# A change to a kernel

A Trainium2 kernel in Tile. Each change is traced through the code before it is run; then its result is given, and at the end why.

## The reference

~~~python
import jax, jax.numpy as jnp
from jax import lax
import numpy as np
D_MODEL = 1024
BATCH = 1
SEQ = 512
DEPTH = 1
D_MIX = D_MODEL
W_CONV = D_MIX // 2
W_LRU = D_MIX - W_CONV
N_CONV_GROUPS = 8
N_LRU_HEADS = 8
LRU_HEAD_DIM = W_LRU // N_LRU_HEADS
CONV_WIDTH = 31
LRU_CONV_WIDTH = 4
LRU_C = 8.0
D_FF = 2816
FFN_RES_SCALE = 0.5
RMS_EPS = 1e-6
LN_EPS = 1e-5
kernel_name = "macaron_conformer_conv_rglru_hybrid"
def rmsnorm(x, g):
    xf = x.astype(jnp.float32)
    y = xf * lax.rsqrt(jnp.mean(xf * xf, axis=-1, keepdims=True) + RMS_EPS)
    return (y * g.astype(jnp.float32)).astype(x.dtype)
def layernorm(x, g, b):
    xf = x.astype(jnp.float32)
    mu = jnp.mean(xf, axis=-1, keepdims=True)
    xc = xf - mu
    var = jnp.mean(xc * xc, axis=-1, keepdims=True)
    y = xc * lax.rsqrt(var + LN_EPS)
    return (y * g.astype(jnp.float32) + b.astype(jnp.float32)).astype(x.dtype)
def swiglu_ffn(x, w_gate, w_up, w_down):
    return (jax.nn.silu(x @ w_gate) * (x @ w_up)) @ w_down
def causal_depthwise_conv(x, w, b):
    k = w.shape[0]
    c = x.shape[-1]
    out = lax.conv_general_dilated(
        x, w[:, None, :].astype(x.dtype), window_strides=(1,), padding=[(k - 1, 0)],
        dimension_numbers=("NWC", "WIO", "NWC"), feature_group_count=c)
    return out + b.astype(x.dtype)
def block_diag_linear(x, w, b):
    bsz, s, _ = x.shape
    xh = x.reshape(bsz, s, N_LRU_HEADS, LRU_HEAD_DIM)
    y = jnp.einsum("bshi,hij->bshj", xh, w.astype(x.dtype))
    return y.reshape(bsz, s, W_LRU) + b.astype(x.dtype)
def rg_lru(x, w_a, b_a, w_x, b_x, lam):
    xf = x.astype(jnp.float32)
    r = jax.nn.sigmoid(block_diag_linear(x, w_a, b_a).astype(jnp.float32))
    i = jax.nn.sigmoid(block_diag_linear(x, w_x, b_x).astype(jnp.float32))
    log_a = -LRU_C * r * jax.nn.softplus(-lam.astype(jnp.float32))
    a = jnp.exp(log_a)
    mult = jnp.sqrt(-jnp.expm1(2.0 * log_a))
    bterm = mult * (i * xf)
    def combine(lhs, rhs):
        a1, b1 = lhs
        a2, b2 = rhs
        return a1 * a2, a2 * b1 + b2
    _, h = lax.associative_scan(combine, (a, bterm), axis=1)
    return h.astype(x.dtype)
def hybrid_mixer(h, w_in, conv_dw, conv_dw_bias, conv_ln_g, conv_ln_b,
                 lru_conv_w, lru_conv_b, lru_w_a, lru_b_a, lru_w_x, lru_b_x, lru_lambda, w_out):
    z = h @ w_in
    c_val, c_gate, r_x, r_gate = jnp.split(
        z, [W_CONV, 2 * W_CONV, 2 * W_CONV + W_LRU], axis=-1)
    u = c_val * jax.nn.sigmoid(c_gate)
    u = causal_depthwise_conv(u, conv_dw, conv_dw_bias)
    u = jax.nn.silu(layernorm(u, conv_ln_g, conv_ln_b))
    xr = causal_depthwise_conv(r_x, lru_conv_w, lru_conv_b)
    yr = rg_lru(xr, lru_w_a, lru_b_a, lru_w_x, lru_b_x, lru_lambda)
    yr = yr * jax.nn.gelu(r_gate, approximate=True)
    return jnp.concatenate([u, yr], axis=-1) @ w_out
def setup_inputs(seed: int = 0) -> dict:
    key = jax.random.key(seed)
    ks = jax.random.split(key, 32)
    f32 = jnp.float32
    nrm = lambda k, shape, scale: jax.random.normal(k, shape, f32) * scale
    gain = lambda k, n: 1.0 + 0.02 * jax.random.normal(k, (n,), f32)
    d_in = 2 * W_CONV + 2 * W_LRU
    u = jax.random.uniform(ks[20], (W_LRU,), f32, 0.9, 0.999)
    a0 = u ** (1.0 / LRU_C)
    lru_lambda = jnp.log(a0) - jnp.log1p(-a0)
    return {
        "x": jax.random.normal(ks[0], (BATCH, SEQ, D_MODEL), f32),
        "ffn1_norm": gain(ks[1], D_MODEL),
        "ffn1_w_gate": nrm(ks[2], (D_MODEL, D_FF), D_MODEL ** -0.5),
        "ffn1_w_up": nrm(ks[3], (D_MODEL, D_FF), D_MODEL ** -0.5),
        "ffn1_w_down": nrm(ks[4], (D_FF, D_MODEL), D_FF ** -0.5),
        "mix_norm": gain(ks[5], D_MODEL),
        "w_in": nrm(ks[6], (D_MODEL, d_in), D_MODEL ** -0.5),
        "conv_dw": nrm(ks[7], (CONV_WIDTH, W_CONV), CONV_WIDTH ** -0.5),
        "conv_dw_bias": nrm(ks[8], (W_CONV,), 0.02),
        "conv_ln_g": gain(ks[9], W_CONV),
        "conv_ln_b": nrm(ks[10], (W_CONV,), 0.02),
        "lru_conv_w": nrm(ks[11], (LRU_CONV_WIDTH, W_LRU), LRU_CONV_WIDTH ** -0.5),
        "lru_conv_b": nrm(ks[12], (W_LRU,), 0.02),
        "lru_w_a": nrm(ks[13], (N_LRU_HEADS, LRU_HEAD_DIM, LRU_HEAD_DIM), LRU_HEAD_DIM ** -0.5),
        "lru_b_a": nrm(ks[14], (W_LRU,), 0.02),
        "lru_w_x": nrm(ks[15], (N_LRU_HEADS, LRU_HEAD_DIM, LRU_HEAD_DIM), LRU_HEAD_DIM ** -0.5),
        "lru_b_x": nrm(ks[16], (W_LRU,), 0.02),
        "lru_lambda": lru_lambda,
        "w_out": nrm(ks[17], (D_MIX, D_MODEL), D_MIX ** -0.5),
        "ffn2_norm": gain(ks[18], D_MODEL),
        "ffn2_w_gate": nrm(ks[19], (D_MODEL, D_FF), D_MODEL ** -0.5),
        "ffn2_w_up": nrm(ks[21], (D_MODEL, D_FF), D_MODEL ** -0.5),
        "ffn2_w_down": nrm(ks[22], (D_FF, D_MODEL), D_FF ** -0.5),
        "final_norm": gain(ks[23], D_MODEL),
    }
def reference(x, ffn1_norm, ffn1_w_gate, ffn1_w_up, ffn1_w_down, mix_norm, w_in,
              conv_dw, conv_dw_bias, conv_ln_g, conv_ln_b, lru_conv_w, lru_conv_b,
              lru_w_a, lru_b_a, lru_w_x, lru_b_x, lru_lambda, w_out,
              ffn2_norm, ffn2_w_gate, ffn2_w_up, ffn2_w_down, final_norm):
    for _ in range(DEPTH):
        x = x + FFN_RES_SCALE * swiglu_ffn(rmsnorm(x, ffn1_norm), ffn1_w_gate, ffn1_w_up, ffn1_w_down)
        x = x + hybrid_mixer(rmsnorm(x, mix_norm), w_in, conv_dw, conv_dw_bias, conv_ln_g, conv_ln_b,
                             lru_conv_w, lru_conv_b, lru_w_a, lru_b_a, lru_w_x, lru_b_x,
                             lru_lambda, w_out)
        x = x + FFN_RES_SCALE * swiglu_ffn(rmsnorm(x, ffn2_norm), ffn2_w_gate, ffn2_w_up, ffn2_w_down)
    return rmsnorm(x, final_norm)
_drawn_inputs = setup_inputs
def setup_inputs(seed=0):
    import zlib
    import numpy as np
    out = dict(_drawn_inputs(seed))
    spreads = {}
    factors = {'ffn1_norm': 5.973,
     'mix_norm': 4.944,
     'conv_dw_bias': 30.064,
     'conv_ln_g': 50.944,
     'conv_ln_b': 56.488,
     'lru_b_a': 32.127,
     'lru_b_x': 23.253,
     'ffn2_norm': 8.0,
     'final_norm': 8.474,
     'lru_conv_b': 3.748}
    for name, (base, spread) in spreads.items():
        noise = np.random.default_rng([zlib.crc32(name.encode()), seed]).standard_normal(out[name].shape)
        drawn = base * np.exp(spread * noise) if base else spread * noise
        out[name] = __import__('jax').numpy.asarray(drawn.astype(out[name].dtype))
    for name, factor in factors.items():
        out[name] = (out[name] * factor).astype(out[name].dtype)
    return out
~~~

## The kernel

This version passes the check below. Parts that the changes do not touch are left out, as marked.

~~~python
from contextlib import ExitStack
import concourse.bass as bass
import concourse.tile as tile
from concourse import mybir
from concourse.masks import make_identity
from concourse._compat import with_exitstack
F32 = mybir.dt.float32
F32R = mybir.dt.float32r
AF = mybir.ActivationFunctionType
ALU = mybir.AluOpType
P = 128
D = 1024
KT = 8
# ... lines 14 to 26 stand in the diff
PR_LRU = 0
# ... lines 28 to 33 stand in the diff
A, B, ALL = (0, HT), (HT, HT), (0, T)
# ... lines 35 to 45 stand in the diff
    nc = tc.nc
    V, S, G, PE = nc.vector, nc.scalar, nc.gpsimd, nc.tensor
    cp = ctx.enter_context(tc.tile_pool(name="cp", bufs=1))
    wp = ctx.enter_context(tc.tile_pool(name="wp", bufs=4))
    sp = ctx.enter_context(tc.tile_pool(name="sp", bufs=2))
    pb = ctx.enter_context(tc.tile_pool(name="pb", bufs=8, space=bass.MemoryType.PSUM))
    dp = ctx.enter_context(tc.tile_pool(name="dp", bufs=1, space=bass.MemoryType.DRAM))
    uid = [0]
    def nm(s):
        uid[0] += 1
        return f"{s}_{uid[0]}"
    def const(shape, name, dt=F32):
        return cp.tile(shape, dt, name=name, tag=name)
    def bank(name):
        return pb.tile([P, T], F32, name=nm(name), tag="pb")
    def slot(shape, name, dt=F32):
        return sp.tile(shape, dt, name=nm(name), tag="act", bufs=ACT_BUFS)
    def two(name, dt=F32):
        return [slot([P, 2, T], name, dt) for _ in range(2)]
    xt = [const([P, D], f"xt{t}") for t in range(4)]
    neghalf = const([P, 1], "neghalf")
    lneps = const([P, 1], "lneps")
    nsp = const([P, 4], "nsp")
    h_hi = const([P, KT, T], "h_hi", F32R)
    h_lo = const([P, KT, T], "h_lo", F32R)
    ident = const([P, P], "ident")
    ones = const([P, P], "ones")
# ... lines 73 to 81 stand in the diff
    nc.sync.dma_start(xt[1], x[P:2 * P, :])
    def load_gain(i):
        g = sp.tile([P, D], F32, name=nm("gbc"), tag="gbc", bufs=1)
        nc.sync.dma_start(g, gains[i:i + 1, :].broadcast_to([P, D]))
        return g
    clock = {"pe": 0.0, "dve": 0.0, "pool": 0.0}
    chains, convs, pool_convs, sides, done = [], [], [], [], {}
    def dve(us):
        clock["dve"] = max(clock["dve"], clock["pe"] - 3.0) + us
    def step_chains():
        for c in list(chains):
            with tc.high_priority(offset=c[0]):
                if next(c[1], None) is None:
                    chains.remove(c)
    def step_convs():
        while convs and clock["dve"] < clock["pe"]:
            with tc.high_priority(offset=PR_CONV):
                us = next(convs[0], None)
# ... lines 100 to 103 left out
        while pool_convs and clock["pool"] < clock["pe"]:
            clock["pool"] = max(clock["pool"], clock["pe"] - 3.0)
            with tc.high_priority(offset=PR_CONV):
                us = next(pool_convs[0], None)
            if us is None:
                pool_convs.pop(0)
            else:
                clock["pool"] += us
    def step():
        step_chains()
        step_convs()
    def need(key):
        while key not in done:
            assert chains or convs or pool_convs, key
# ... lines 118 to 144 stand in the diff
            for s in u.slabs:
                if s not in first:
                    first[s] = i
                    order.append(s)
                last[s] = i
        put, live, used = [0, 0, 0], 0, 0
        for i, u in enumerate(units):
            while used < len(order) and first[order[used]] <= i:
                used += 1
            for stage in range(3):
                while put[stage] < min(used + AHEAD[stage], len(order)):
                    s = order[put[stage]]
# ... lines 157 to 166 stand in the diff
                        slab_lo(s)
                    put[stage] += 1
# ... lines 169 to 180 stand in the diff
                            sides.remove(g)
            if u.evac is not None:
                u.evac()
    def split_ahead(srcs, kept):
# ... lines 185 to 191 stand in the diff
            G.dma_start(dst[:, 1, :], lo.bitcast(F32))
            yield 1
    def mm_feat(ps, s, t0, n):
        hi = s.hi.rearrange("p (k f) -> p k f", k=KT)
        lo = s.lo.rearrange("p (k f) -> p k f", k=KT)
        for i, (w, h) in enumerate(((hi, h_hi), (hi, h_lo), (lo, h_hi))):
# ... lines 198 to 203 stand in the diff
        ss = sp.tile([P, 2], F32, name=nm("ss"), tag="ss", bufs=4)
        S.activation(xn, xt[t], AF.Square, scale=1.0 / 32.0, accum_out=ss[:, 0:1])
        ins = G.tensor_scalar_add(ss[:, 0:1], ss[:, 0:1], RMS_EPS)
        if not pinned[0]:
            tc.keep_in_program_order(ins)
        G.tensor_tensor(out=ss[:, 1:2], in0=ss[:, 0:1], in1=neghalf, op=ALU.pow)
        return xn, ss
    def norm_scale(t, xs, g):
        xn, ss = xs
        if not isinstance(g, list):
            V.scalar_tensor_tensor(out=xn, in0=xt[t], scalar=ss[:, 1:2], in1=g,
# ... lines 215 to 217 left out
        for oh in range(2):
            sl = slice(oh * 512, (oh + 1) * 512)
            V.scalar_tensor_tensor(out=xn[:, sl], in0=xt[t][:, sl], scalar=ss[:, 1:2],
                                   in1=g[oh], op0=ALU.mult, op1=ALU.mult)
    def transposed(t, xs):
        pts = []
        for hf in range(2):
            pt = bank("ptr").rearrange("p (a b) -> p a b", a=4)
            for k in range(4):
                ins = PE.transpose(pt[:, k, :], xs[0][:, (hf * 4 + k) * P:(hf * 4 + k + 1) * P],
                                   ident)
                if pinned[0]:
                    tc.keep_in_program_order(ins)
            dst = (slice(None), slice(hf * 4, hf * 4 + 4), slice(t * P, (t + 1) * P))
            S.copy(h_hi[dst], pt)
            pts.append((pt, dst))
        return pts
    def transposed_lo(pts):
# ... lines 236 to 242 stand in the diff
        yield 1
        for t, x_ in zip(ts, xs):
# ... lines 245 to 258 stand in the diff
            mm_feat(box[key][:, :n], s, t0, n)
        def gate_out(t0, n):
            box["s"] = sp.tile([P, T], F32, name=nm("sg"), tag="sg", bufs=2)
            S.activation(box["s"][:, :n], box["gate"][:, :n], AF.Silu)
        def up_out(t0, n):
            s, a = box["s"], acts[j]
            V.tensor_mul(s[:, :n], box["up"][:, :n], s[:, :n])
            S.copy(a[:, 0, t0:t0 + n], s[:, :n])
            V.tensor_sub(a[:, 1, t0:t0 + n], s[:, :n], a[:, 0, t0:t0 + n].bitcast(F32))
            dve(0.8 if n == 256 else 1.3)
        out_ = []
        for t0, n in parts:
            us = 5.44 * n / 512
# ... lines 272 to 281 stand in the diff
        PE.matmul(ps, ahi, wlo, start=False, stop=False)
        PE.matmul(ps, alo, whi, start=False, stop=last)
    def add_res(t, oh, ps, scale):
        sl = xt[t][:, oh * 512:(oh + 1) * 512]
        V.scalar_tensor_tensor(out=sl, in0=ps, scalar=scale, in1=sl,
                               op0=ALU.mult, op1=ALU.add)
        dve(0.66)
    def cols(oh):
# ... lines 290 to 296 stand in the diff
                box["ps"] = [bank("pd") for _ in range(4)]
            for j in range(2):
# ... lines 299 to 314 stand in the diff
        def part(k, s, ts):
            if k == 0:
                for t in ts:
                    box[t] = [bank("pd") for _ in range(2)]
# ... lines 319 to 343 stand in the diff
            mm_feat(box[key][:, :n], s, t0, n)
        def gate_out(n):
# ... lines 346 to 352 stand in the diff
                    pool_convs.append(conv_pool(c))
                else:
                    convs.append(conv_dve(c))
        out_ = []
        for t0, n in parts:
            us = 5.44 * n / 512
            out_.append(Unit([sgt], us, lambda t0=t0, n=n: product("g", sgt, t0, n),
                             lambda n=n: gate_out(n)))
            out_.append(Unit([sv], us, lambda t0=t0, n=n: product("v", sv, t0, n),
                             lambda t0=t0, n=n: val_out(t0, n)))
        return out_
    cv, pm = {}, {}
    def conv_out(c):
        return cv.setdefault(c // 2, slot([P, 2, T], "cv"))[:, c % 2, :]
    def channel_sum(key, c, v):
        if key not in pm:
            pm[key] = [bank("pm"), 0]
        ps, n = pm[key]
        PE.matmul(ps, ones, v, start=n == 0, stop=n == 3)
        pm[key][1] += 1
    def conv_done(c):
        channel_sum("mean", c, conv_out(c))
        if pm["mean"][1] == 4:
            chains.append((PR_LN, layernorm()))
# ... lines 377 to 383 stand in the diff
            elif j == 1:
                V.tensor_scalar(out=to, in0=src, scalar1=par(c, P_DW + 1), scalar2=None,
                                op0=ALU.mult)
            else:
                V.scalar_tensor_tensor(out=o if j == TAPS - 2 else to, in0=src,
                                       scalar=par(c, P_DW + j), in1=to,
                                       op0=ALU.mult, op1=ALU.add)
            yield 0.66
        V.tensor_add(o, acc[0], o)
        yield 0.66
        conv_done(c)
    def conv_pool(c):
        acc, o = slot([P, 2, T], "ca"), conv_out(c)
        for j in range(0, TAPS, 2):
# ... lines 398 to 404 stand in the diff
                else:
                    S.activation(to[:, i, :], src, AF.Copy, scale=par(c, P_DW + j + i))
            if j:
                G.tensor_add(acc[:, :n, :], acc[:, :n, :], to[:, :n, :])
                yield 1.25 * n
        G.tensor_add(o, acc[:, 0, :], acc[:, 1, :])
        yield 1.25
        conv_done(c)
    def layernorm():
        mu = pm["mean"][0]
        sq = {}
        yield 1
# ... lines 417 to 430 left out
        hi, lo = two("uhi", F32R), two("ulo", F32R)
        half = [slice(0, HT), slice(HT, T)]
        for i, sl in enumerate(half):
# ... lines 434 to 441 left out
        for i, sl in enumerate(half):
            for c in range(4):
                v, o = conv_out(c)[:, sl], hi[c // 2][:, c % 2, sl]
                V.tensor_sub(lo[c // 2][:, c % 2, sl], v, o.bitcast(F32))
            dve(1.6)
        done["u"] = (hi, lo)
    lr = {}
    def rx_units():
        def product(c, s):
            if c == 0:
                lr["xr"] = two("xr")
            lr[c] = bank("pz")
            mm_feat(lr[c], s, 0, T)
# ... lines 455 to 464 stand in the diff
                chains.append((PR_LRU, lru()))
        out_ = []
        for c in range(4):
            s = Slab(split=ws_in[8 + c])
            out_.append(Unit([s], 5.44, lambda c=c, s=s: product(c, s), lambda c=c: evac(c)))
        return out_
    def rg_units():
        def product(c, s):
            if c == 0:
                lr["gl"] = two("gl")
            lr["g", c] = bank("pz")
            mm_feat(lr["g", c], s, 0, T)
        def evac(c):
            need("roots")
            tc.keep_in_program_order(
                S.activation(lr["gl"][c // 2][:, c % 2, :], lr["g", c], AF.Gelu_apprx_tanh))
            if c == 3:
                done["gl"] = True
        out_ = []
# ... lines 484 to 487 left out
    def lru():
        xr, r, i_, th = lr["xr"], two("r"), two("i"), two("th")
        for c in range(4):
            at = (slice(None), c % 2, slice(None))
# ... lines 492 to 501 left out
        for c in range(4):
            at = (slice(None), c % 2, slice(None))
            S.activation(th[c // 2][at], r[c // 2][at], AF.Tanh, scale=psp[:, c:c + 1])
        for c in range(4):
            at = (slice(None), c % 2, slice(None))
# ... lines 507 to 519 left out
        for _ in range(SCAN_LATER):
            yield 1
        for c in range(4):
            at = (slice(None), c % 2, slice(None))
            pin(V.tensor_tensor_scan(th[c // 2][at], r[c // 2][at], xr[c // 2][at],
                                     0.0, ALU.mult, ALU.add))
            dve(1.2)
        while "gl" not in done or convs:
            yield 1
        hi, lo = two("yhi", F32R), two("ylo", F32R)
        for q in range(2):
            pin(V.tensor_mul(th[q], th[q], lr["gl"][q]))
            S.copy(hi[q], th[q])
            V.tensor_sub(lo[q], th[q], hi[q].bitcast(F32))
            dve(2.4)
# ... lines 535 to 541 stand in the diff
            for t in ts if first else ():
                box[t] = [bank("po") for _ in range(2)]
            for t in ts:
                for oh in halves:
                    for c in cs:
                        at = (slice(None), c % 2, toks(t))
                        mm_tok(box[t][oh], hi[c // 2][at], lo[c // 2][at],
                               slabs[c].hi[:, cols(oh)], slabs[c].lo[:, cols(oh)],
                               first and c == 0, not first and c == 3)
        def fin(t, oh):
            add_res(t, oh, box[t][oh], 1.0)
            if oh:
                after(t)
# ... lines 555 to 558 left out
        out_ = [Unit(sy, 5.44, lambda t=t: part((t,), sy, "y", True)) for t in range(3)]
# ... lines 560 to 566 left out
    def softplus_consts():
        lam = ch[:, :, P_LAM]
        tt = sp.tile([P, 5, 4], F32, name="sc", tag="sc", bufs=1)
# ... lines 570 to 572 left out
        S.activation(e, e, AF.Exp, scale=-1.0)
# ... lines 574 to 581 left out
        V.scalar_tensor_tensor(out=q, in0=q, scalar=1.0, in1=s, op0=ALU.add, op1=ALU.mult)
        V.tensor_scalar_max(na, na, 0.0)
        V.scalar_tensor_tensor(out=q, in0=q, scalar=2.0, in1=na, op0=ALU.mult, op1=ALU.add)
        V.tensor_scalar_mul(psp, q, 8.0)
        V.tensor_scalar_mul(nsp, q, -8.0)
    row1 = sp.tile([1, P], F32, name="row1", tag="sg", bufs=2)
    V.memset(row1, 1.0)
    g1ps = [bank("g1") for _ in range(2)]
    for oh in range(2):
        PE.matmul(g1ps[oh], row1, grow[:, cols(oh)], start=True, stop=True)
    gains_of = {}
    G.memset(neghalf, -0.5)
    make_identity(nc, ident)
# ... lines 595 to 602 stand in the diff
            wv = w.rearrange("(c e) i j -> e i c j", e=2)
            nc.sync.dma_start(bd[0:64, i, :, 0:64], wv[0])
            nc.sync.dma_start(bd[64:128, i, :, 64:128], wv[1])
        softplus_consts()
        gains_of[2] = load_gain(1)
    def gain3():
        gains_of[3] = load_gain(2)
    def then(n):
        return lambda ts: chains.append(
            (PR_NORM, norm_chain(ts, gains_of[n], f"h{n}{ts[0] // 2}")))
    def do(fn):
        return [Unit([], 0.0, fn)]
    def wait(key):
        return do(lambda: need(key))
# ... lines 617 to 666 stand in the diff
    def final_norm(t):
        xn = slot([P, D], "xo")
        ss = sp.tile([P, 4], F32, name=nm("sf"), tag="ss", bufs=4)
        for oh in range(2):
            sl = cols(oh)
            add_res(t, oh, last["ps"][t][oh], 0.5)
            sq = sp.tile([P, 512], F32, name=nm("sqo"), tag="sg", bufs=2)
            S.activation(sq, xt[t][:, sl], AF.Square, scale=1.0 / 32.0,
                         accum_out=ss[:, oh:oh + 1])
            V.tensor_mul(xn[:, sl], xt[t][:, sl], last["g"][:, sl])
        G.tensor_scalar(out=ss[:, 2:3], in0=ss[:, 0:1], scalar1=ss[:, 1:2], scalar2=RMS_EPS,
                        op0=ALU.add, op1=ALU.add)
        G.tensor_tensor(out=ss[:, 3:4], in0=ss[:, 2:3], in1=neghalf, op=ALU.pow)
        for oh in range(2):
            sl = cols(oh)
            if oh == 0:
                V.tensor_scalar_mul(xn[:, sl], xn[:, sl], ss[:, 3:4])
                nc.sync.dma_start(out[t * P:(t + 1) * P, sl], xn[:, sl])
            else:
                S.mul(xn[:, sl], xn[:, sl], ss[:, 3:4])
# ... lines 687 to 697 stand in the diff
def kernel(**inputs):
    import numpy as np
    import concourse.bacc as bacc
    from concourse.bass_utils import run_bass_kernel_spmd
    f = {k: np.asarray(v) for k, v in inputs.items()}
    def feat_slabs(w):
# ... lines 704 to 713 stand in the diff
    chan = np.concatenate(rows, axis=0).reshape(P_N, 4, P).transpose(2, 1, 0)
    arrays = {
        "x": f["x"].reshape(T, D),
        "gains": np.stack([f["ffn1_norm"], f["mix_norm"], f["ffn2_norm"], f["final_norm"]]),
        "w_g1": feat_slabs(f["ffn1_w_gate"]),
        "w_u1": feat_slabs(f["ffn1_w_up"]),
        "w_d1a": down_a(f["ffn1_w_down"]),
        "w_d1b": down_b(f["ffn1_w_down"]),
        "w_in": feat_slabs(f["w_in"]),
        "chan": chan,
        "w_a": f["lru_w_a"],
        "w_x": f["lru_w_x"],
        "w_out": f["w_out"].reshape(8, P, D),
        "w_g2": feat_slabs(f["ffn2_w_gate"]),
        "w_u2": feat_slabs(f["ffn2_w_up"]),
        "w_d2a": down_a(f["ffn2_w_down"]),
# ... lines 730 to 736 stand in the diff
    with tile.TileContext(nc) as tc:
        layer_kernel(tc, *args)
    r = run_bass_kernel_spmd(nc, [arrays], core_ids=[0])
    return r.results[0]["out_0"].reshape(1, T, D)
~~~

## The check

Each version is built for the chip and then run in the instruction-level simulator with its race detector on. The run must end, and the outputs must be finite and agree with the reference within bounds. A version can fail by a data race, a semaphore race, a deadlock, NaN or inf, wrong values, a read of memory that it has not written, or a refusal by the build. The simulator fills memory that was never written with NaN and refuses most reads of bytes that still belong to an earlier tile. Tile gives a tile its slot at its first write; tiles of one tag take their slots in the order in which the code first writes them, while other ready work may be reordered; a deadlock over slots is found when the kernel is built.

## Change 1, to the kernel above

~~~diff
--- before.py
+++ after.py
@@ -14,13 +14,16 @@
 FF = 2816
 FT = 22
 T = 512
-NA = 10
-NB = FT - NA
+HALF = D // 2
+GROUPS = (8, 8, 6)
+NL = GROUPS[2]
 HT = 256
-RAW_BUFS = 3
+RAW_BUFS = 4
 HL_BUFS = 5
-ACT_BUFS = 19
-AHEAD = (5, 3, 2)
+ACT_BUFS = 13
+AHEAD = (8, 4, 3)
+PLAIN = (0, 1, 2, 12, 21)
+ASIDE = 16
 TAPS = 31
 PR_NORM = 800
 PR_CONV = -50
@@ -28,6 +31,8 @@
 PR_LN = 200
 PR_FIRST = 50
 PR_SIDE = -400
+PR_OUT = 300
+PR_COMB = 0
 SCAN_LATER = 5
 RMS_EPS = 1e-6
 LN_EPS = 1e-5
@@ -35,11 +40,15 @@
 (P_DW, P_DWB, P_LNG, P_LNB, P_LW, P_LCB, P_BA, P_BX, P_LAM, P_N) = (
     0, 31, 32, 33, 34, 38, 39, 40, 41, 42)
 class Slab:
-    def __init__(self, src=None, split=None, in_act=False):
-        self.src, self.split, self.in_act = src, split, in_act
+    def __init__(self, src=None, split=None, home=None, off=0):
+        self.src, self.split, self.home, self.off = src, split, home, off
+class Block:
+    home, split = None, None
+    def __init__(self, pair, kind):
+        self.pair, self.kind = pair, kind
 class Unit:
-    def __init__(self, slabs, us, mm, evac=None):
-        self.slabs, self.us, self.mm, self.evac = slabs, us, mm, evac
+    def __init__(self, slabs, us, mm, evac=None, aside=False):
+        self.slabs, self.us, self.mm, self.evac, self.aside = slabs, us, mm, evac, aside
 @with_exitstack
 def layer_kernel(ctx: ExitStack, tc, x, gains, w_g1, w_u1, w_d1a, w_d1b, w_in,
                  chan, w_a, w_x, w_out, w_g2, w_u2, w_d2a, w_d2b, out):
@@ -73,9 +82,9 @@
     ch = const([P, 4, P_N], "ch")
     bd = const([P, 2, 4, P], "bd")
     psp = const([P, 4], "psp")
-    ub = const([P, 4, 30 + T], "ub")
-    rxb = const([P, 4, 3 + T], "rxb")
-    const([P, 8], "even")
+    def shared(i, dt=F32R):
+        n = 34 * 64 if i < 2 else 32 * 64
+        return sp.tile([P, n], dt, name=nm(f"sx{i}"), tag=f"sx{i}", bufs=1)
     nc.sync.dma_start(xt[0], x[0:P, :])
     grow = sp.tile([1, D], F32, name="grow", tag="gbc", bufs=1)
     nc.sync.dma_start(grow, gains[0:1, :])
@@ -118,27 +127,63 @@
             clock["pe"] += 2.0
             step()
         return done[key]
+    def load(src):
+        raw = wp.tile([P, D], F32, name=nm("raw"), tag="raw", bufs=RAW_BUFS)
+        nc.sync.dma_start(raw, src)
+        return raw
+    def hl_tile(off):
+        hl = wp.tile([P, 2 * D + 64], F32R, name=nm("hl"), tag="hl", bufs=HL_BUFS)
+        return hl[:, off:off + 2 * D]
     def slab_load(s):
-        if s.split is None:
-            s.raw = wp.tile([P, D], F32, name=nm("raw"), tag="raw", bufs=RAW_BUFS)
-            nc.sync.dma_start(s.raw, s.src)
+        if isinstance(s, Block):
+            if s.kind == "g":
+                s.pair["g"] = load(s.pair["gate"])
+            elif s.kind == "t12":
+                s.pair["u"] = load(s.pair["up"])
+        elif s.split is None:
+            s.raw = load(s.src)
     def slab_hi(s):
-        if s.in_act:
-            s.hi, s.lo = slot([P, D], "whi", F32R), slot([P, D], "wlo", F32R)
+        if isinstance(s, Block):
+            block_hi(s)
+            return
+        if s.home is not None:
+            s.hi, s.lo = s.home()
         else:
-            hl = wp.tile([P, 2, D], F32R, name=nm("hl"), tag="hl", bufs=HL_BUFS)
-            s.hi, s.lo = hl[:, 0, :], hl[:, 1, :]
+            hl = hl_tile(s.off)
+            s.hi, s.lo = hl[:, 0:D], hl[:, D:2 * D]
         if s.split is None:
             S.copy(s.hi, s.raw)
-        elif s.in_act:
+        elif s.home is not None:
             nc.sync.dma_start(s.hi.bitcast(F32), s.split[:, 0, :])
             nc.sync.dma_start(s.lo.bitcast(F32), s.split[:, 1, :])
         else:
-            nc.sync.dma_start(hl.bitcast(F32), s.split)
+            nc.sync.dma_start(hl.bitcast(F32).rearrange("p (s d) -> p s d", s=2), s.split)
     def slab_lo(s):
         if s.split is None:
             V.tensor_sub(s.lo, s.raw, s.hi.bitcast(F32))
             dve(1.15)
+    def block_hi(s):
+        p = s.pair
+        b11, b21 = p["g"][:, 0:HALF], p["g"][:, HALF:D]
+        b12, b22 = p["u"][:, 0:HALF], p["u"][:, HALF:D]
+        if s.kind in ("t12", "t34"):
+            t = wp.tile([P, D], F32, name=nm("tt"), tag="tt", bufs=2)
+            a, b = t[:, 0:HALF], t[:, HALF:D]
+            if s.kind == "t12":
+                p["t2"] = b
+                V.tensor_sub(a, b12, b11)
+                V.tensor_sub(b, b22, a)
+            else:
+                V.tensor_sub(a, b22, b12)
+                V.tensor_sub(b, b21, p["t2"])
+            dve(1.37)
+            s.raw = t
+        else:
+            s.raw = p["g"] if s.kind == "g" else b22
+        n = HALF if s.kind == "b22" else D
+        hl = hl_tile(ASIDE)
+        s.hi, s.lo = hl[:, 0:n], hl[:, D:D + n]
+        S.copy(s.hi, s.raw)
     def run(units):
         order, last, first = [], {}, {}
         for i, u in enumerate(units):
@@ -157,10 +202,10 @@
                     if stage == 0:
                         slab_load(s)
                     elif stage == 1:
-                        if live >= HL_BUFS and put[1] >= used and not s.in_act:
+                        if live >= HL_BUFS and put[1] >= used and s.home is None:
                             break
                         slab_hi(s)
-                        live += not s.in_act
+                        live += s.home is None
                     else:
                         if put[2] >= put[1]:
                             break
@@ -169,12 +214,12 @@
             u.mm()
             for s in u.slabs:
                 if last[s] == i:
-                    live -= not s.in_act
+                    live -= s.home is None
             n = round(u.us / 2.72)
             for _ in range(n):
                 clock["pe"] += u.us / n
                 step()
-            if n:
+            if u.aside:
                 for g in sides[:1]:
                     with tc.high_priority(offset=PR_SIDE):
                         if next(g, None) is None:
@@ -185,7 +230,6 @@
         for src, dst in zip(srcs, kept):
             raw, hi, lo = slot([P, D], "sraw"), slot([P, D], "shi", F32R), slot([P, D], "slo", F32R)
             nc.sync.dma_start(raw, src)
-            yield 1
             S.copy(hi, raw)
             V.tensor_sub(lo, raw, hi.bitcast(F32))
             G.dma_start(dst[:, 0, :], hi.bitcast(F32))
@@ -198,6 +242,13 @@
             for k in range(KT):
                 PE.matmul(ps, w[:, k, :], h[:, k, t0:t0 + n],
                           start=(i == 0 and k == 0), stop=(i == 2 and k == KT - 1))
+    def mm_block(ps, b, a, first):
+        (whi, wlo), (hhi, hlo) = b, a
+        for i, (w, h) in enumerate(((whi, hhi), (whi, hlo), (wlo, hhi))):
+            for k in range(4):
+                PE.matmul(ps[:, 0:HT], w[:, k * P:(k + 1) * P], h[:, k, :],
+                          start=(first and i == 0 and k == 0), stop=(i == 2 and k == 3),
+                          skip_group_check=not first)
     pinned = [False]
     def norm_stats(t):
         xn = slot([P, D], "xn")
@@ -236,7 +287,40 @@
         for pt, dst in pts:
             V.tensor_sub(h_lo[dst], pt, h_hi[dst].bitcast(F32))
             dve(0.66)
-    def norm_chain(ts, g, key=None):
+    def quarters(t, pts, q):
+        (p0, _), (p1, _) = pts
+        at = (slice(None), slice(None), toks(t % 2))
+        for key in ("a11", "a12") if t == 0 else ("s1", "s3") if t == 2 else ():
+            q[key] = slot([P, 4, HT], key)
+        if t < 2:
+            S.copy(q["a11"][at], p0)
+            S.copy(q["a12"][at], p1)
+        else:
+            S.copy(q["s1"][at], p1)
+            V.tensor_add(q["s1"][at], p0, q["s1"][at])
+            V.tensor_sub(q["s3"][at], q["a11"][at], p0)
+            dve(1.4)
+        if t == 3:
+            chains.append((PR_COMB, sums(q)))
+    def sums(q):
+        yield 1
+        V.tensor_sub(q["a11"], q["s1"], q["a11"])
+        V.tensor_sub(q["a12"], q["a12"], q["a11"])
+        dve(2.4)
+        yield 1
+        for i, key in enumerate(("s1", "a11", "s3", "a12")):
+            to = shared(i)[:, 0:2 * D].rearrange("p (s k t) -> p s k t", s=2, k=4)
+            S.copy(to[:, 0], q[key])
+            V.tensor_sub(to[:, 1], q[key], to[:, 0].bitcast(F32))
+            dve(1.2)
+            q[f"S{i + 1}"] = (to[:, 0], to[:, 1])
+            if i % 2:
+                yield 1
+        for key, ks, ts in (("A11", 0, A), ("A12", 4, A), ("A22", 4, B)):
+            at = (slice(None), slice(ks, ks + 4), slice(ts[0], ts[0] + ts[1]))
+            q[key] = (h_hi[at], h_lo[at])
+        done[q["name"]] = True
+    def norm_chain(ts, g, key=None, q=None):
         xs = [norm_stats(t) for t in ts]
         for t, x_ in zip(ts, xs):
             norm_scale(t, x_, g)
@@ -245,14 +329,17 @@
             p = transposed(t, x_)
             yield 1
             transposed_lo(p)
+            if q is not None:
+                quarters(t, p, q)
         if key is not None:
             done[key] = True
     class Acts(dict):
         def __missing__(self, j):
             self[j] = slot([P, 2, T], "act", F32R)
             return self[j]
-    def ffn_units(acts, j, wg, wu, parts):
-        sg_, su_ = Slab(wg[j]), Slab(wu[j])
+    def ffn_units(acts, j, g, u_, parts):
+        off = ASIDE if len(parts) == 2 else 0
+        sg_, su_ = Slab(g, off=off), Slab(u_, off=off)
         box = {}
         def product(key, s, t0, n):
             box[key] = bank("p" + key)
@@ -272,10 +359,60 @@
             out_.append(Unit([sg_], us, lambda t0=t0, n=n: product("gate", sg_, t0, n),
                              lambda t0=t0, n=n: gate_out(t0, n)))
             out_.append(Unit([su_], us, lambda t0=t0, n=n: product("up", su_, t0, n),
-                             lambda t0=t0, n=n: up_out(t0, n)))
+                             lambda t0=t0, n=n: up_out(t0, n), n == T))
         return out_
+    def seven_units(acts, j, g, u_, q):
+        pair = {"gate": g, "up": u_}
+        bg, bt, b2, bt2 = (Block(pair, k) for k in ("g", "t12", "b22", "t34"))
+        right = {"B11": (bg, 0), "B21": (bg, 1), "T1": (bt, 0), "T2": (bt, 1), "B22": (b2, 0),
+                 "T3": (bt2, 0), "T4": (bt2, 1)}
+        box = {}
+        h0, h1 = slice(0, HT), slice(HT, T)
+        def product(to, b, a, first):
+            if first:
+                box[to] = bank("p" + to)
+            blk, i = right[b]
+            sl = slice(i * HALF, (i + 1) * HALF)
+            mm_block(box[to], (blk.hi[:, sl], blk.lo[:, sl]), q[a], first)
+        def evac(to, fn):
+            with tc.high_priority(offset=PR_OUT):
+                fn(box[to][:, 0:HT])
+        def m1(ps):
+            box["s"] = sp.tile([P, T], F32, name=nm("sg"), tag="sg", bufs=2)
+            S.copy(box["s"][:, h0], ps)
+        def m5(ps):
+            box["m"] = sp.tile([P, T], F32, name=nm("um"), tag="um", bufs=2)
+            S.copy(box["m"][:, h1], ps)
+        def u2(ps):
+            S.copy(box["m"][:, h0], ps)
+        def c11(ps):
+            V.tensor_add(box["s"][:, h0], ps, box["s"][:, h0])
+            S.activation(box["s"][:, h0], box["s"][:, h0], AF.Silu)
+            dve(0.42)
+        def c12(ps):
+            V.tensor_add(box["m"][:, h0], ps, box["m"][:, h0])
+            dve(0.42)
+        def c22(ps):
+            V.tensor_add(box["m"][:, h1], ps, box["m"][:, h1])
+            dve(0.42)
+        def c21(ps):
+            s, a = box["s"], acts[j]
+            S.activation(s[:, h1], ps, AF.Silu)
+            V.tensor_mul(s, s, box["m"])
+            S.copy(a[:, 0, :], s)
+            V.tensor_sub(a[:, 1, :], s, a[:, 0, :].bitcast(F32))
+            dve(1.4)
+        units = []
+        for to, b, a, first, fn in (("x", "B11", "A11", True, m1), ("z", "T1", "S1", True, m5),
+                                    ("x", "T2", "S2", False, u2), ("w", "B21", "A12", True, c11),
+                                    ("z", "B22", "S4", False, c12), ("x", "T3", "S3", False, c22),
+                                    ("x", "T4", "A22", False, c21)):
+            units.append(Unit([right[b][0]], 1.41,
+                              lambda to=to, b=b, a=a, first=first: product(to, b, a, first),
+                              lambda to=to, fn=fn: evac(to, fn)))
+        return units
     def early_units(acts, wg, wu, between):
-        e = [ffn_units(acts, j, wg, wu, [A, B]) for j in range(2)]
+        e = [ffn_units(acts, j, wg[j], wu[j], [A, B]) for j in range(2)]
         return e[0][:2] + e[1][:2] + between + e[0][2:] + e[1][2:]
     def mm_tok(ps, ahi, alo, whi, wlo, first, last):
         PE.matmul(ps, ahi, whi, start=first, stop=False)
@@ -290,7 +427,7 @@
         return slice(oh * 512, (oh + 1) * 512)
     def toks(t):
         return slice(t * P, (t + 1) * P)
-    def down_a_units(wd, acts):
+    def down_a_units(wd, acts, n):
         box = {}
         def unit(oh, kp, s):
             if kp == 0:
@@ -299,16 +436,16 @@
                 k = 2 * kp + j
                 for t in range(4):
                     mm_tok(box["ps"][t], acts[k][:, 0, toks(t)], acts[k][:, 1, toks(t)],
-                           s.hi[:, cols(j)], s.lo[:, cols(j)], k == 0, k == NA - 1)
+                           s.hi[:, cols(j)], s.lo[:, cols(j)], k == 0, k == n - 1)
         def fin(oh):
             for t in range(4):
                 add_res(t, oh, box["ps"][t], 0.5)
         out_ = []
         for oh in range(2):
-            for kp in range(NA // 2):
+            for kp in range(n // 2):
                 s = Slab(wd[oh, kp])
                 out_.append(Unit([s], 5.44, lambda oh=oh, kp=kp, s=s: unit(oh, kp, s),
-                                 (lambda oh=oh: fin(oh)) if kp == NA // 2 - 1 else None))
+                                 (lambda oh=oh: fin(oh)) if kp == n // 2 - 1 else None, True))
         return out_
     def down_b_units(wd, acts, after):
         box = {}
@@ -319,25 +456,27 @@
             for t in ts:
                 for oh in range(2):
                     mm_tok(box[t][oh], acts[k][:, 0, toks(t)], acts[k][:, 1, toks(t)],
-                           s.hi[:, cols(oh)], s.lo[:, cols(oh)], k == 0, k == NB - 1)
+                           s.hi[:, cols(oh)], s.lo[:, cols(oh)], k == 0, k == NL - 1)
         def fin(ts):
             for t in ts:
                 for oh in range(2):
                     add_res(t, oh, box[t][oh], 0.5)
             after(ts)
-        slabs = [Slab(wd[k]) for k in range(NB)]
-        out_ = [Unit([s], 5.44, lambda k=k, s=s: part(k, s, (0, 1, 2, 3)))
-                for k, s in enumerate(slabs[:NB - 4])]
+        slabs = [Slab(wd[k]) for k in range(NL)]
+        out_ = [Unit([s], 5.44, lambda k=k, s=s: part(k, s, (0, 1, 2, 3)), None, True)
+                for k, s in enumerate(slabs[:NL - 4])]
         for ts in ((0, 1), (2, 3)):
-            for k in range(NB - 4, NB):
+            for k in range(NL - 4, NL):
                 out_.append(Unit([slabs[k]], 2.72,
                                  lambda k=k, ts=ts: part(k, slabs[k], ts),
-                                 (lambda ts=ts: fin(ts)) if k == NB - 1 else None))
+                                 (lambda ts=ts: fin(ts)) if k == NL - 1 else None))
         return out_
+    mx = {}
     def par(c, i):
         return ch[:, c, i:i + 1]
     def zc_units(c, parts):
-        sgt, sv = Slab(split=ws_in[4 + c]), Slab(split=ws_in[c])
+        off = ASIDE if len(parts) == 2 else 0
+        sgt, sv = Slab(split=ws_in[4 + c], off=off), Slab(split=ws_in[c], off=off)
         box = {}
         def product(key, s, t0, n):
             box[key] = bank("pz")
@@ -346,7 +485,7 @@
             box["s"] = sp.tile([P, T], F32, name=nm("sgc"), tag="sg", bufs=2)
             S.activation(box["s"][:, :n], box["g"][:, :n], AF.Sigmoid)
         def val_out(t0, n):
-            V.tensor_mul(ub[:, c, 30 + t0:30 + t0 + n], box["v"][:, :n], box["s"][:, :n])
+            V.tensor_mul(mx["ub"][:, c, 30 + t0:30 + t0 + n], box["v"][:, :n], box["s"][:, :n])
             dve(0.7)
             if t0 + n == T:
                 if c == 1:
@@ -377,7 +516,7 @@
     def conv_dve(c):
         acc, o = [bank("pc"), bank("pc")], conv_out(c)
         for j in range(TAPS):
-            src, to = ub[:, c, j:j + T], acc[j % 2]
+            src, to = mx["ub"][:, c, j:j + T], acc[j % 2]
             if j == 0:
                 V.tensor_scalar(out=to, in0=src, scalar1=par(c, P_DW),
                                 scalar2=par(c, P_DWB), op0=ALU.mult, op1=ALU.add)
@@ -398,7 +537,7 @@
             n = min(2, TAPS - j)
             to = acc if j == 0 else slot([P, 2, T], "cm")
             for i in range(n):
-                src = ub[:, c, j + i:j + i + T]
+                src = mx["ub"][:, c, j + i:j + i + T]
                 if j + i == 0:
                     S.activation(to[:, i, :], src, AF.Identity, scale=par(c, P_DW),
                                  bias=par(c, P_DWB))
@@ -455,10 +594,10 @@
         def evac(c):
             pz, acc = lr[c], bank("px")
             S.activation(acc, pz, AF.Identity, scale=par(c, P_LW + 3), bias=par(c, P_LCB))
-            S.copy(rxb[:, c, 3:3 + T], pz)
+            S.copy(mx["rxb"][:, c, 3:3 + T], pz)
             for k in range(3):
                 V.scalar_tensor_tensor(out=lr["xr"][c // 2][:, c % 2, :] if k == 2 else acc,
-                                       in0=rxb[:, c, k:k + T], scalar=par(c, P_LW + k),
+                                       in0=mx["rxb"][:, c, k:k + T], scalar=par(c, P_LW + k),
                                        in1=acc, op0=ALU.mult, op1=ALU.add)
                 dve(0.69)
             if c == 3:
@@ -535,7 +674,14 @@
         done["y"] = (hi, lo)
     def out_units(after):
         sy = [Slab(split=ws_out[4 + c]) for c in range(4)]
-        su = [Slab(split=ws_out[c], in_act=c > 0) for c in range(4)]
+        def two_parts(make):
+            t = make()
+            return t[:, 0:D], t[:, D:2 * D]
+        def tt():
+            return wp.tile([P, D], F32, name=nm("tt"), tag="tt", bufs=2).bitcast(F32R)
+        homes = [None, lambda: two_parts(lambda: shared(2)), lambda: two_parts(lambda: shared(3)),
+                 lambda: (tt(), tt())]
+        su = [Slab(split=ws_out[c], home=homes[c]) for c in range(4)]
         box = {}
         def part(ts, slabs, key, first, cs=range(4), halves=(0, 1)):
             hi, lo = need(key)
@@ -595,8 +741,10 @@
     G.memset(ones, 1.0 / 512.0)
     G.memset(lneps, LN_EPS)
     G.memset(bd, 0.0)
-    G.memset(ub[:, :, 0:30], 0.0)
-    G.memset(rxb[:, :, 0:3], 0.0)
+    def mixer_inputs():
+        for i, (key, n) in enumerate((("ub", 30), ("rxb", 3))):
+            mx[key] = shared(i, F32)[:, 0:4 * (n + T)].rearrange("p (c t) -> p c t", c=4)
+            G.memset(mx[key][:, :, 0:n], 0.0)
     def mixer_params():
         nc.sync.dma_start(ch, chan)
         for i, w in enumerate((w_a, w_x)):
@@ -617,50 +765,71 @@
     def rest_of_x():
         for t in (2, 3):
             nc.sync.dma_start(xt[t], x[t * P:(t + 1) * P, :])
-        chains.append((PR_FIRST, norm_chain((2, 3), g1ps, "h11")))
+        chains.append((PR_FIRST, norm_chain((2, 3), g1ps, "h11", q1)))
     def drams(name, n):
         return [dp.tile([P, 2, D], F32, name=f"{name}{i}", tag=f"{name}{i}") for i in range(n)]
     ws_in, ws_out = drams("wsi", 16), drams("wso", 8)
-    u = []
-    a1, b1, a2, b2 = Acts(), Acts(), Acts(), Acts()
+    q1, q2 = {"name": "q1"}, {"name": "q2"}
+    def ffn(a0, wg, wu, wd, q, between=()):
+        us, late, acts = [], [], [a0] + [Acts() for _ in GROUPS[1:]]
+        js = iter(range(FT))
+        def put(more, n):
+            us.extend(more[:n] + late + more[n:])
+            late.clear()
+        ready = False
+        for gi, n in enumerate(GROUPS):
+            for i in range(n):
+                j = next(js)
+                if j < 2:
+                    continue
+                if j in PLAIN:
+                    put(ffn_units(acts[gi], i, wg[j], wu[j], [ALL]), 1)
+                    continue
+                if not ready:
+                    us.extend(wait(q["name"]))
+                    ready = True
+                m = seven_units(acts[gi], i, wg[j], wu[j], q)
+                put(m[:6], 2)
+                late.append(m[6])
+            if gi < 2:
+                put(down_a_units(wd[gi], acts[gi], n), 1)
+            if gi == 0:
+                us.extend(between)
+        assert not late
+        return us, acts[2]
+    for_later = [w_in[i] for i in range(16)] + [w_out[i] for i in range(8)]
+    a1, a2 = Acts(), Acts()
     e = early_units(a1, w_g1, w_u1, wait("h11"))
-    u += e[:1] + do(rest_of_x) + e[1:]
-    u += do(lambda: sides.append(split_ahead(
-        [w_in[i] for i in range(16)] + [w_out[i] for i in range(8)], ws_in + ws_out)))
-    for j in range(2, NA):
-        u += ffn_units(a1, j, w_g1, w_u1, [ALL])
-    u += down_a_units(w_d1a, a1)
-    u += do(mixer_params)
-    for j in range(NB):
-        u += ffn_units(b1, j, w_g1[NA:], w_u1[NA:], [ALL])
+    u = e[:1] + do(rest_of_x) + e[1:]
+    u += do(lambda: sides.append(split_ahead(for_later, ws_in + ws_out)))
+    f1, b1 = ffn(a1, w_g1, w_u1, w_d1a, q1, do(mixer_params))
+    u += f1
     u += down_b_units(w_d1b, b1, then(2))
+    u += do(mixer_inputs)
     z0, z1 = zc_units(0, [A, B]), zc_units(1, [A, B])
     u += wait("h20") + z0[:2] + z1[:2] + wait("h21") + z0[2:] + z1[2:] + do(gain3)
     u += zc_units(2, [ALL])
     u += rx_units() + zc_units(3, [ALL]) + rg_units()
     u += out_units(lambda t: chains.append(
-        (PR_NORM, norm_chain((t,), gains_of[3], f"h3{t // 2}" if t % 2 else None))))
+        (PR_NORM, norm_chain((t,), gains_of[3], f"h3{t // 2}" if t % 2 else None, q2))))
     u += wait("h30")
     u += early_units(a2, w_g2, w_u2, wait("h31"))
-    for j in range(2, NA):
-        u += ffn_units(a2, j, w_g2, w_u2, [ALL])
-    u += down_a_units(w_d2a, a2)
-    for j in range(NB):
-        u += ffn_units(b2, j, w_g2[NA:], w_u2[NA:], [ALL])
+    f2, b2 = ffn(a2, w_g2, w_u2, w_d2a, q2)
+    u += f2
     last = {}
     def final(k, s):
         if k == 0:
             last["ps"] = [[bank("pdl"), bank("pdl")] for _ in range(4)]
             last["g"] = load_gain(3)
         last[k] = s
-        if k < NB - 4:
+        if k < NL - 4:
             for t in range(4):
                 for oh in range(2):
                     final_mm(t, oh, k)
-        elif k == NB - 1:
+        elif k == NL - 1:
             for t in range(4):
                 for oh in range(2):
-                    for kk in range(NB - 4, NB):
+                    for kk in range(NL - 4, NL):
                         final_mm(t, oh, kk)
             for t in range(4):
                 final_norm(t)
@@ -687,11 +856,11 @@
                 nc.scalar.dma_start(out[t * P:(t + 1) * P, sl], xn[:, sl])
     def final_mm(t, oh, k):
         mm_tok(last["ps"][t][oh], b2[k][:, 0, toks(t)], b2[k][:, 1, toks(t)],
-               last[k].hi[:, cols(oh)], last[k].lo[:, cols(oh)], k == 0, k == NB - 1)
-    slabs = [Slab(w_d2b[k]) for k in range(NB)]
+               last[k].hi[:, cols(oh)], last[k].lo[:, cols(oh)], k == 0, k == NL - 1)
+    slabs = [Slab(w_d2b[k]) for k in range(NL)]
     for k, s in enumerate(slabs):
-        u.append(Unit([s] if k < NB - 1 else slabs[NB - 4:], 5.44, lambda k=k, s=s: final(k, s)))
-    for _ in norm_chain((0, 1), g1ps):
+        u.append(Unit([s] if k < NL - 1 else slabs[NL - 4:], 5.44, lambda k=k, s=s: final(k, s)))
+    for _ in norm_chain((0, 1), g1ps, None, q1):
         pass
     pinned[0] = True
     run(u)
@@ -704,10 +873,11 @@
         n = w.shape[1] // P
         return w.reshape(KT, P, n, P).transpose(2, 1, 0, 3).reshape(n, P, KT * P)
     def down_a(w):
-        w = w[:NA * P].reshape(NA // 2, 2, P, 2, 512)
-        return w.transpose(3, 0, 2, 1, 4).reshape(2, NA // 2, P, D)
+        n = GROUPS[0]
+        w = w[:2 * n * P].reshape(2, n // 2, 2, P, 2, 512)
+        return w.transpose(0, 4, 1, 3, 2, 5).reshape(2, 2, n // 2, P, D)
     def down_b(w):
-        return w[NA * P:].reshape(NB, P, D)
+        return w[-NL * P:].reshape(NL, P, D)
     rows = [f["conv_dw"]] + [f[k][None] for k in ("conv_dw_bias", "conv_ln_g", "conv_ln_b")]
     rows += [f["lru_conv_w"]]
     rows += [f[k][None] for k in ("lru_conv_b", "lru_b_a", "lru_b_x", "lru_lambda")]
@@ -730,7 +900,8 @@
         "w_d2b": down_b(f["ffn2_w_down"]),
     }
     arrays = {"in_" + k: np.ascontiguousarray(v) for k, v in arrays.items()}
-    nc = bacc.Bacc("TRN2", target_bir_lowering=False, num_devices=1)
+    nc = bacc.Bacc("TRN2", target_bir_lowering=False, num_devices=1,
+                   dynamic_dma_scratch_size=4096)
     args = [nc.dram_tensor(k, a.shape, mybir.dt.from_np(a.dtype), kind="ExternalInput").ap()
             for k, a in arrays.items()]
     args.append(nc.dram_tensor("out_0", (T, D), F32, kind="ExternalOutput").ap())
~~~

### Trace

1. Hunks in order.
- Constants: `GROUPS = (8, 8, 6)`, `RAW_BUFS` 4, `ACT_BUFS` 13, `AHEAD = (8, 4, 3)`, `PLAIN`, `ASIDE = 16`.
- `Slab` gains `home` and `off`; new `Block`; `Unit.aside`.
- `ub`, `rxb` leave `cp`; tags `sx0` to `sx3`, one slot each.
- `hl` becomes `[P, 2*D+64]` with an offset; `block_hi` uses tag `tt` (2 slots).
- `run`: sides step only on `aside` units. `split_ahead` loses one `yield`.
- `mm_block`, `quarters`, `sums`, `seven_units`: a seven-product scheme; tags `um`, `sg`, `pb`, `act`.
- Down units take `n` and `NL`; the convolutions read `mx`; `out_units` gets homes; `mixer_inputs`; `ffn`; host `down_a`; DMA scratch 4096.

2. Algebra. A is tokens by features, B = [gate | up]. In `feat_slabs` columns 0:512 are k = 0..3, so `b11`, `b21` are the gate halves and `b12`, `b22` the up halves. T1 = B12−B11, T2 = B22−T1, T3 = B22−B12, T4 = B21−T2. S1 = A21+A22 (`p0 + p1` for t ≥ 2), S3 = A11−A21, S2 = S1−A11 (into `a11`), S4 = A12−S2. The keys `("s1","a11","s3","a12")` map to S1, S2, S3, S4. Bank x: M1; then U2 = M1+S2T2; then +S3T3; then +A22(B21−T2). Bank z: M5 = S1T1; then +S4B22. C11 = A12B21+M1; C12 = U2+M5+S4B22; C22 = U2+S3T3+M5; C21 = U2+S3T3−A22(T2−B21). These are the Winograd forms. `quarters` for t = 2, 3 reads `a11` at `toks(t % 2)` before `sums` overwrites it. The values close.

3. PSUM. Bank x is reopened with `start=False` after `stop=True`. The Trainium skill, "PSUM — Partial Sum Buffer", states that the last flag clears nothing and that a synchronised read in mid-group is allowed. Only `first` products set `start`, each on a fresh bank: x, z, w. The readers `m1`, `u2`, `c22` only read x, and Tile orders the next matmul behind them. `V.tensor_add(q["s1"][at], p0, q["s1"][at])` has one PSUM input, which is why `p1` is copied first. With `put(m[:6], 2)` the old x is released by the late `c21`, after the new x and z open: four banks. At a group end `put(down..., 1)` holds four `pd` banks plus x; unit kp = 0 reads `acts[0]`, `acts[1]`, and `acts[7]` is written by the late unit before kp = 3. j = 21 is plain and flushes `late`. Eight banks suffice.

4. Tags `sg`, `um`, `tt`. `m1` of the next tile takes the second `sg` slot while the old one waits for `c21`; a plain tile's `gate_out` does the same. `c21` comes at most two units later, so two slots hold. `tt`: t12 is read last by `V.tensor_sub(b, b21, p["t2"])` of t34 and by its own `slab_lo`. The next t12 needs that slot. Order per tile is g, t12, b22, t34; stage 2 trails stage 1 by about one slab, so lo(t12) is traced well before the next t12, four slabs on. `slab_lo` on a Block: `s.raw` and `s.lo` are 512 wide for `b22`, 1024 otherwise. Shapes agree.

5. Tag `raw`, 4 slots, `AHEAD[0] = 8`. In a run of Blocks eight slabs carry four loads. In a run of plain slabs up to eight loads are traced ahead, and a load waits on the sync queue for `slab_lo` four loads back. Could that block a DMA which this `slab_lo` needs? At unit 0, `used = 1`, nine slabs are traced: g0, u0, g1, u1, g2, u2, g3 pair, u3, and a b22 with no load. The load of g2 needs lo(g0), which needs only g0. That of u3 (eighth load) needs lo(u1), whose `hl` is the fourth of five. None of these loads waits for anything that needs `xt[2]`, so the `xt[2]` DMA traced behind them is not blocked. The passing ratio was 5 loads on 3 slots; later loads wait on slabs at most four back, which need `hl` slots freed by earlier matmuls. No cycle appears in these trips.

6. `split_ahead` coverage. One `next` now splits one source. FFN1 `aside` units: plain `up` units with `n == T` at j = 2, 12, 21 give 3; `down_a_units` give 2 × (2 × 4) = 16; `down_b_units` give `NL - 4` = 2. The total is 21, against 24 sources. So `ws_in[0..15]` and `ws_out[0..4]` are written in FFN1, and `ws_out[5]`, `[6]`, `[7]` are not.

7. Is there a later step before their first read? `zc_units` and `rx_units` build `Unit` with four arguments, so `aside` is False. The second pass of `down_b_units` also passes four. `do` units are never aside. The printed `out_units` line `Unit(sy, 5.44, lambda t=t: part(...))` has none. The constructor in `rg_units` is left out (lines 484 to 487), but the diff does not touch it, and the old `Unit` took no fifth argument, so it is False there too. Correction check on the count: lines 272 to 281 show the gate unit without the flag, the early `[A, B]` units have n = 256, and `seven_units` passes none. j in 2..21 that are plain: 2, 12, 21. In `down_a_units`: `for oh in range(2)`, `kp in range(n // 2)` = 8 per group, two groups. The `sides.append` precedes j = 2. The count of 21 stands. `need` steps only chains and convs. The old code stepped on every unit with `n`, two steps per source, over some 60 units.

8. Consequence. `sy = [Slab(split=ws_out[4 + c])]` reads `ws_out[4..7]`. `slab_hi` traces `dma_start(hl..., s.split)` from `ws_out[5]` during the mixer. The write of `ws_out[5]` is traced at the 22nd aside unit, which is j = 2 of FFN2, after that read. Does `for_later` order help? It is `w_in` 0..15, then `w_out` 0..7, zipped with `ws_in + ws_out`; index 21 is `ws_out[5]`. The generator removed one `yield`; the remaining one follows both `G.dma_start` lines, so step k writes source k−1. Three DRAM tiles are thus read with no earlier writer in program order, and no dependency holds the read. The later write is ordered after the read as write-after-read.

9. Remaining places. `sx0`: q1's S1, then `ub` (4 × 542 = 2168 ≤ 2176), `su` homes on `sx2`, `sx3`, then q2; each follows the last reader of the one before. The pads are set by `mixer_inputs` before the convolutions. SBUF in KiB: xt 16, h 32, bd 4, act 52, raw 16, hl 41.25, tt 8, sx 33, gbc 4, sg 4, um 4, small about 2: near 216 against 220. In bytes the large tags give 219,392; ident, ones, ch and small tiles add about 2,100; the limit is about 225,000, so it fits. `act` with 13 slots: eight acts plus three split tiles fit; the mixer's peak lies partly in lines left out.

10. Weighing. The read of unwritten `ws_out[5..7]` is certain on every schedule by the count in steps 6 and 7. A slot deadlock on `act` or a build refusal would come earlier, but neither follows from the printed lines. The expected failure is a read of memory never written; NaN in the mixer output is the next likely form.

Verdict before the run: it reads memory that it has not written, or goes out of bounds (chance of passing: 10 in 100).

### Result

The version produced NaN or inf.

~~~text
NonfiniteError: wso5_122 has 262144 nan elements, 100%
~~~

## Trying a fix

Steps 6 to 8 found it: `wso5_122`, wholly NaN (262144 elements, P × 2 × D), is `ws_out[5]`, source 22 against 21 `aside` steps. A repair must supply three steps before the mixer; the eight second-pass units of `down_b_units` run there, before any `ws_out` read.

~~~diff
--- before.py
+++ after.py
@@ -470,5 +470,5 @@
                 out_.append(Unit([slabs[k]], 2.72,
                                  lambda k=k, ts=ts: part(k, slabs[k], ts),
-                                 (lambda ts=ts: fin(ts)) if k == NL - 1 else None))
+                                 (lambda ts=ts: fin(ts)) if k == NL - 1 else None, True))
         return out_
     mx = {}
~~~

The count before the mixer rises from 21 to 29, above the 24 sources, so `ws_out[5]` to `ws_out[7]` are written before they are read. Steps 22 to 24 fall before the first `fin`, so their `act` tiles precede the norm tiles: six activations and three split tiles leave four of 13 slots. The remaining risk is a second fault that the NaN hid, in the mixer, FFN2 or the error of the seven-product sums. Chance of passing: 77 in 100.

The patched version passed the check.

The run confirms the count: with `aside` on the second pass, the check finds no unwritten read; the patched version was not run on a chip. The patch cures the fault and adds more flags than needed: after three steps that write, a fourth only ends the generator, and the last four units find `sides` empty. The try's "must supply three steps before the mixer" is too strict: three steps on the units of `zc_units`, inside the mixer, would also be traced before `ws_out[5]` is loaded for `out_units`. It gives up nothing of the change beyond keeping these splits in the second pass.

## Why change 1 failed

The rule comes from the code: every `split` tile must be written before its slab is loaded, and Tile cannot make a read wait for a write that stands later in program order. Before the change `if n:` protected these lines: it gave 66 units between `sides.append` and the mixer for the 48 steps of 24 sources. A chip would be harmed too, since three slabs of `w_out` would come from DRAM bytes that this run has not yet written.

The trace in hindsight. The forecast was right in its cause. Step 6 decided it by its count, and steps 7 and 8 confirmed it. The check reported the unwritten read as NaN, in `wso5_122` itself and not in the mixer output that step 10 named. Step 3 is false in "four banks": `c11` and `c12` have already released the old w and z, so three are live (old x, new x, new z). Step 5 is false in "at most four back": in a run of Blocks the load for a `g` slab needs a slot of the pair two values of j earlier, which that pair's `t34` reads last, five slabs back; its finding of no cycle stands. Step 7 inferred the left-out constructor in `rg_units` from the old signature. Step 9 assumed that 4096 is the scratch per partition, and left the `act` peak open. The failing version was built and ran as far as the NaN, and the patched version, with all pools unchanged, passed, which settles the doubts on space, slot deadlock, build refusal and the values of the seven-product scheme.

To carry over. When a change alters which units advance a background generator, or how many `yield`s it has per item, count, for each item, the steps traced before its first read, and check that they reach the step that writes that item. A total that covers the first consumer, or the number of items that one consumer reads, is not enough: here 21 steps covered all of `ws_in`, and exceeded the eight tiles of `ws_out`, but did not reach `ws_out[5]`.
